# A change to a kernel

A Trainium2 kernel in Tile. Each change is traced through the code before it is run; then its result is given, and at the end why.

## The inputs

From the reference program:

~~~python
D_MODEL = 1024
BATCH = 1
SEQ = 512
DEPTH = 2
N_EVEN = (DEPTH + 1) // 2
N_ODD = DEPTH // 2
NORM_EPS = 1e-6
SSD_HEAD_DIM = 64
SSD_HEADS = 16
SSD_GROUPS = 2
SSD_HEADS_PER_GROUP = SSD_HEADS // SSD_GROUPS
SSD_STATE = 128
SSD_CHUNK = 128
CONV_WIDTH = 4
D_SSM = SSD_HEADS * SSD_HEAD_DIM
CONV_DIM = D_SSM + 2 * SSD_GROUPS * SSD_STATE
GLA_HEADS = 4
GLA_KEY_DIM = D_MODEL // 2
GLA_VAL_DIM = D_MODEL
GLA_HEAD_K = GLA_KEY_DIM // GLA_HEADS
GLA_HEAD_V = GLA_VAL_DIM // GLA_HEADS
GLA_GATE_RANK = 16
GLA_GATE_NORM = 16.0
GLA_CHUNK = 64
IN_SIZES = (D_SSM, CONV_DIM, SSD_HEADS, GLA_KEY_DIM, GLA_KEY_DIM, GLA_VAL_DIM, GLA_VAL_DIM, GLA_GATE_RANK)
IN_COLS = sum(IN_SIZES)
MIX_WIDTH = D_SSM + GLA_VAL_DIM
MLA_HEADS = 16
MLA_NOPE = 64
MLA_ROPE = 32
MLA_V = 64
MLA_Q_RANK = 384
MLA_KV_RANK = 256
ROPE_THETA = 10000.0
ATTN_BLOCK = 128
FFN_HIDDEN = -(-(8 * D_MODEL) // (3 * 256)) * 256
kernel_name = 'hybrid_ssd_gla_mla_trunk'
~~~

The reference program's inputs, by name, type and shape:

~~~text
x: float32 [1, 512, 1024]
mix_norm_even: float32 [1, 1024]
w_in_even: float32 [1, 1024, 5664]
conv_w: float32 [1, 4, 1536]
conv_b: float32 [1, 1536]
dt_bias: float32 [1, 16]
a_log: float32 [1, 16]
d_skip: float32 [1, 16]
ssd_norm: float32 [1, 1024]
gla_gk_w2: float32 [1, 16, 512]
gla_gk_b: float32 [1, 512]
gla_norm: float32 [1, 256]
w_out_even: float32 [1, 2048, 1024]
mix_norm_odd: float32 [1, 1024]
w_dqkv: float32 [1, 1024, 672]
q_lora_norm: float32 [1, 384]
w_uq: float32 [1, 384, 1536]
kv_lora_norm: float32 [1, 256]
w_ukv: float32 [1, 256, 2048]
q_nope_norm: float32 [1, 64]
q_rope_norm: float32 [1, 32]
k_nope_norm: float32 [1, 64]
k_rope_norm: float32 [1, 32]
w_o_mla: float32 [1, 1024, 1024]
ffn_norm: float32 [2, 1024]
w_gate: float32 [2, 1024, 2816]
w_up: float32 [2, 1024, 2816]
w_down: float32 [2, 2816, 1024]
~~~

## The kernel

This version passes the check below. Parts that the changes do not touch are left out, as marked.

~~~python
from contextlib import ExitStack
import concourse.bass as bass
import concourse.tile as tile
from concourse import mybir
from concourse.masks import make_identity
from concourse._compat import with_exitstack
F32 = mybir.dt.float32
F32R = mybir.dt.float32r
I32 = mybir.dt.int32
BF16 = mybir.dt.bfloat16
AF = mybir.ActivationFunctionType
ALU = mybir.AluOpType
AX = mybir.AxisListType
PSUM = bass.MemoryType.PSUM
DRAM = bass.MemoryType.DRAM
P = 128
T = 512
D = 1024
KD = 8
HID = 2816
KH = HID // P
EPS = 1e-6
AHEAD = 90
VALUES = (2, 3, 7)
SC = 4
NACC = 3
PROJ = (0, 2)
R0F = 7
PV = {}
# ... lines 30 to 37 left out
NPV = _n
@with_exitstack
def kernel_body(ctx: ExitStack, tc: tile.TileContext, A, yT, stop=99):
    nc = tc.nc
    V, S, G, E = nc.vector, nc.scalar, nc.gpsimd, nc.tensor
    const = ctx.enter_context(tc.tile_pool(name="const", bufs=1))
    res = ctx.enter_context(tc.tile_pool(name="res", bufs=1))
    wp = ctx.enter_context(tc.tile_pool(name="wp", bufs=3))
    pacc = ctx.enter_context(tc.tile_pool(name="pacc", bufs=NACC, space=PSUM))
    dpool = ctx.enter_context(tc.tile_pool(name="dpool", bufs=1, space=DRAM))
    cnt = [0]
    def nm(s):
        cnt[0] += 1
        return f"{s}_{cnt[0]}"
    def acc():
        return pacc.tile([P, T], F32, tag="acc", name=nm("acc"))
    phase = {}
    def open_phase(**tags):
        if phase:
            phase["pool"].__exit__(None, None, None)
        phase["pool"] = tc.tile_pool(name=nm("pph"), bufs=1, space=PSUM)
        phase["p"] = phase["pool"].__enter__()
        phase["tags"] = tags
    def aux(tag="st"):
        while isinstance(phase["tags"][tag], str):
            tag = phase["tags"][tag]
        return phase["p"].tile([P, T], F32, tag=tag, name=nm(tag), bufs=phase["tags"][tag])
    dtgk_raw = wp.tile([P, KD * P], F32, tag="wraw", name="dtgk_raw", bufs=2)[:, :KD * 48]
    nc.sync.dma_start(dtgk_raw.rearrange("p (k m) -> p k m", k=KD), A["w_dtgk"])
    X = []
    for c in range(KD):
        t = res.tile([P, T], F32, tag=f"x{c}", name=f"x{c}")
        nc.sync.dma_start(t, A["xT"][c * P:(c + 1) * P, :])
        X.append(t)
    pv = const.tile([P, NPV], F32, name="pv")
    nc.scalar.dma_start(pv, A["pv"])
    warm = const.tile([1, 1], F32, name="warm")
    V.memset(warm, 0.0)
    S.activation(warm, warm, AF.Square)
    idle = res.tile([P, T], BF16, tag="sq", name="idle", bufs=2)
    V.memset(idle, 0.0)
    ps = acc()
    for j in range(8):
        E.matmul(ps, idle[:, 0:P], idle, start=True, stop=True)
    def col(name, i=0, lo=0, hi=P):
        j = PV[name] + i
        return pv[lo:hi, j:j + 1]
    ident = const.tile([P, P], F32, name="ident")
    make_identity(nc, ident)
    ones = const.tile([P, 32], F32, name="ones")
    G.memset(ones, 1.0)
    ones_r = const.tile([P, P], F32R, name="ones_r")
    G.tensor_copy(ones_r, ones[:, 0:1].to_broadcast([P, P]))
    tri = const.tile([P, P], F32, name="tri")
    G.memset(tri, 1.0)
    G.affine_select(out=tri, in_=tri, compare_op=ALU.is_ge, fill=0.0, base=0,
                    pattern=[[1, P]], channel_multiplier=-1)
    tri_i = const.tile([P, P], I32, name="tri_i")
    G.memset(tri_i, 1)
    G.affine_select(out=tri_i, in_=tri_i, compare_op=ALU.is_ge, fill=0, base=0,
                    pattern=[[1, P]], channel_multiplier=-1)
    def split(raw_ap, th, tl, bufs, pool):
        hi = pool.tile([P, T], F32R, tag=th, name=nm(th), bufs=bufs)
        lo = pool.tile([P, T], F32R, tag=tl, name=nm(tl), bufs=bufs)
        S.copy(hi, raw_ap)
        V.tensor_tensor(lo, raw_ap, hi.bitcast(F32), ALU.subtract)
        return hi, lo
    def weight(src, kc, m):
        with tc.high_priority(offset=AHEAD):
            return weight_now(src, kc, m)
    def weight_now(src, kc, m):
        raw = wp.tile([P, KD * P], F32, tag="wraw", name=nm("wraw"), bufs=2)
        r = raw[:, :kc * m]
        nc.sync.dma_start(r.rearrange("p (k m) -> p k m", k=kc), src)
        return parts(r, kc, m)
    def parts(r, kc, m):
        hi = wp.tile([P, KD * P], F32R, tag="whi", name=nm("whi"))
        lo = wp.tile([P, KD * P], F32R, tag="wlo", name=nm("wlo"))
        S.copy(hi[:, :kc * m], r)
        V.tensor_tensor(lo[:, :kc * m], r, hi.bitcast(F32)[:, :kc * m], ALU.subtract)
        return (hi[:, :kc * m].rearrange("p (k m) -> p k m", k=kc),
                lo[:, :kc * m].rearrange("p (k m) -> p k m", k=kc))
    def mm3(out, ah, al, bh, bl, first, last):
        E.matmul(out, ah, bh, start=first, stop=False)
        E.matmul(out, ah, bl, start=False, stop=False)
        E.matmul(out, al, bh, start=False, stop=last)
    def dense(ps, w, xs):
        n = len(xs)
        for k, (xh, xl) in enumerate(xs):
            mm3(ps, w[0][:, k, :], w[1][:, k, :], xh, xl, k == 0, k == n - 1)
    def rsqrt(pool, m, shape, tag, ytag=""):
        h = pool.tile(shape, I32, tag=tag + "i", name=nm(tag + "i"), bufs=1)
        y = pool.tile(shape, F32, tag=tag + ytag + "y", name=nm(tag + "y"), bufs=1)
        t = pool.tile(shape, F32, tag=tag + "t", name=nm(tag + "t"), bufs=1)
        V.tensor_scalar(h, m.bitcast(I32), 1, None, ALU.logical_shift_right)
        V.tensor_scalar(y.bitcast(I32), h, -1.0, float(0x5F3759DF), ALU.mult, ALU.add)
        for _ in range(3):
            V.tensor_tensor(t, y, y, ALU.mult)
            V.scalar_tensor_tensor(t, m, -0.5, t, ALU.mult, ALU.mult)
            V.scalar_tensor_tensor(y, t, 1.5, y, ALU.add, ALU.mult)
        return y
    def rstd(ssq, n, pool, tag):
        hi = const.tile([P, T], F32R, tag="rsa", name=nm("rsa"))
        lo = const.tile([P, T], F32R, tag="rsb", name=nm("rsb"))
        S.copy(hi, ssq)
        V.tensor_tensor(lo, ssq, hi.bitcast(F32), ALU.subtract)
        ps = aux()
        E.matmul(ps, ones_r, hi, start=True, stop=False)
        E.matmul(ps, ones_r, lo, start=False, stop=True)
        m, t = ssq, const.tile([P, T], F32, tag="rsa", name=nm("rst"))
        R = pool.tile([P, T], F32, tag=tag, name=nm(tag), bufs=1)
        V.tensor_scalar(m, ps, 1.0 / n, EPS, ALU.mult, ALU.add)
        V.tensor_scalar(R.bitcast(I32), m.bitcast(I32), 1, None, ALU.logical_shift_right)
        V.tensor_scalar(R.bitcast(I32), R.bitcast(I32), -1.0, float(0x5F3759DF), ALU.mult, ALU.add)
        c0, c1, c = 1.87662431, -1.25214904, 0.375524917
        V.tensor_tensor(t, R, R, ALU.mult)
# ... lines 154 to 160 left out
    class Norm:
        def __init__(self, gain, off, pool=res):
            self.gain, self.off, self.pool = gain, off, pool
            self.parts = []
            self.ssq = None
        def add(self, c, later=False):
            x = X[c]
            hi = self.pool.tile([P, T], F32R, tag=f"xh{c}", name=nm("xh"))
            lo = self.pool.tile([P, T], F32R, tag=f"xl{c}", name=nm("xl"))
            g = col(self.gain, self.off + c)
            self.last = S.activation(hi, x, AF.Copy, scale=g)
            V.scalar_tensor_tensor(lo, x, g, hi.bitcast(F32), ALU.mult, ALU.subtract)
            self.parts.append((hi, lo))
            if not later:
                self.square(c)
        def square(self, c, behind=None):
            x = X[c]
            sq = res.tile([P, T], F32, tag="sq", name=nm("sq"), bufs=2)
            i = S.activation(sq, x, AF.Square)
            if behind is not None:
                tc.add_manual_dep(i.ins, behind.ins.name,
                                  mybir.DependencyInfo(mybir.DependencyClass.NoSync,
                                                       mybir.DependencyReason.DATA),
                                  reason="squares once all parts are split")
            if self.ssq is None:
                self.ssq = sq
            else:
                V.tensor_tensor(sq, self.ssq, sq, ALU.add)
                self.ssq = sq
        def done(self):
            self.R = rstd(self.ssq, D, res, "R")
            return self.R
    def tok_scalar(R):
        ps = aux()
        for c in range(4):
            E.transpose(ps[:, c * P:(c + 1) * P], R[:, c * P:(c + 1) * P], ident)
        r = const.tile([P, 4], F32, tag="rtok", name=nm("rtok"))
        V.tensor_copy(r, ps.rearrange("p (c x) -> p c x", c=4)[:, :, 0])
        return r
    def gate(pool, tag, ps, R, bufs):
        h = pool.tile([P, T], F32, tag="cva", name=nm(tag + "h"), bufs=2)
        V.scalar_tensor_tensor(h, ps, 0.5, R, ALU.mult, ALU.mult)
        t = pool.tile([P, T], F32, tag="cvt", name=nm(tag + "t"), bufs=2)
        S.activation(t, h, AF.Tanh)
        g = pool.tile([P, T], F32, tag=tag, name=nm(tag), bufs=bufs)
        V.scalar_tensor_tensor(g, t, 1.0, h, ALU.add, ALU.mult)
        return g
    open_phase(st=1, a1=1, a2=2)
    nrm = Norm("n_even", 0)
    w_dtgk = parts(dtgk_raw, KD, 48)
    for c in range(KD):
        nrm.add(c, later=True)
    for c in range(KD):
        nrm.square(c, nrm.last)
    R = nrm.done()
    xp = nrm.parts
    def out_round(r, parts, nxt=None):
        for m2 in range(4):
            w = weight(A["w_out"][r, m2], 4, 256)
            for j in range(2):
                m = 2 * m2 + j
                ps = acc()
                dense(ps, (w[0][:, :, j * P:(j + 1) * P], w[1][:, :, j * P:(j + 1) * P]), parts)
                V.tensor_tensor(X[m], X[m], ps, ALU.add)
                if nxt is not None:
                    nxt.add(m)
    ffn_norm = Norm("n_ffn", 0)
    mixp = tc.tile_pool(name="mixp", bufs=8)
    mix = mixp.__enter__()
    def to_parts(src):
        return split(src, "mxh", "mxl", 5, mix)
    with tc.tile_pool(name="gkp", bufs=1) as gkp:
        rtok = tok_scalar(R)
        ps = aux("a1")
        dense(ps[:48], w_dtgk, xp)
        dg = res.tile([P, T], F32, tag="sq", name="dg", bufs=2)
        V.tensor_tensor(dg[:48], ps[:48], R[:48], ALU.mult)
        gx = gkp.tile([80, T], F32R, name="gx")
        G.memset(gx.bitcast(I32), 0)
        S.copy(gx[32:48, :], dg[32:48, :])
        S.copy(gx[0:16, :], dg[32:48, :])
        V.tensor_tensor(gx[64:80, :], dg[32:48, :], gx[32:48, :].bitcast(F32), ALU.subtract)
        dtb = gkp.tile([P, 16], F32, name="dtb")
        nc.sync.dma_start(dtb, A["dt_bias"].partition_broadcast(P))
        alog = gkp.tile([P, 16], F32, name="alog")
        nc.sync.dma_start(alog, A["a_log"].partition_broadcast(P))
        ps = aux()
        for c in range(4):
            E.transpose(ps[:, 16 * c:16 * c + 16], dg[0:16, c * P:(c + 1) * P], ident[0:16, 0:16])
        dr = gkp.tile([P, 4, 16], F32, name="dr")
        V.tensor_tensor(dr, ps[:, :64].rearrange("p (c h) -> p c h", c=4),
                        dtb.unsqueeze(1).to_broadcast([P, 4, 16]), ALU.add)
        da = gkp.tile([P, 4, 16], F32, name="da")
        S.activation(da, dr, AF.Abs)
        S.activation(da, da, AF.Exp, scale=-1.0)
        db = gkp.tile([P, 4, 16], F32, name="db")
        V.tensor_scalar(db, da, 2.0, None, ALU.add)
        V.reciprocal(db, db)
        V.tensor_tensor(da, da, db, ALU.mult)
        V.tensor_tensor(db, da, da, ALU.mult)
        dp = gkp.tile([P, 4, 16], F32, name="dp")
        V.tensor_scalar(dp, db, 1.0 / 15, None, ALU.mult)
        for n in (13, 11, 9, 7, 5, 3):
            V.scalar_tensor_tensor(dp, dp, 1.0 / n, db, ALU.add, ALU.mult)
        V.scalar_tensor_tensor(dp, dp, 1.0, da, ALU.add, ALU.mult)
        V.tensor_scalar(dr, dr, 0.0, None, ALU.max)
        dt = gkp.tile([P, 4, 16], F32, name="dt")
        V.scalar_tensor_tensor(dt, dp, 2.0, dr, ALU.mult, ALU.add)
        av = gkp.tile([P, 16], F32, name="av")
        S.activation(av, alog, AF.Exp)
        at = gkp.tile([P, 4, 16], F32, name="at")
        V.scalar_tensor_tensor(at, dt, -1.0, av.unsqueeze(1).to_broadcast([P, 4, 16]),
                               ALU.mult, ALU.mult)
        ps = aux()
        for c in range(4):
            E.matmul(ps[:16, c * P:(c + 1) * P], at[:, c, :], tri, start=True, stop=True)
        acf = gkp.tile([16, T], F32, name="acf")
        V.tensor_copy(acf, ps[:16])
        acd = dpool.tile([16, T], F32, name="acd")
        nc.sync.dma_start(acd, acf)
        ps = aux()
        for c in range(4):
            E.transpose(ps[:, 16 * c:16 * c + 16], acf[:, c * P:(c + 1) * P], ident[0:16, 0:16])
        act = gkp.tile([P, 4, 16], F32, name="act")
        V.tensor_copy(act, ps[:, :64].rearrange("p (c h) -> p c h", c=4))
        with tc.tile_pool(name="ssd", bufs=2) as sp:
            cw = sp.tile([P, 60], F32, name="cw", bufs=1)
            j = PV["conv_w"]
            V.tensor_scalar(cw, pv[:, j:j + 60], 0.5, None, ALU.mult)
            def conv(i, tag, bufs, bank=acc):
# ... lines 291 to 293 left out
                xpad = sp.tile([P, T + 3], F32, tag="xpad", name=nm("xpad"))
                G.memset(xpad[:, 0:3], 0.0)
                V.tensor_tensor(xpad[:, 3:], ps, R, ALU.mult)
                a = sp.tile([P, T], F32, tag="cva", name=nm("cva"))
                S.activation(a, xpad[:, 3:], AF.Identity, bias=cw[:, 48 + i:49 + i],
                             scale=cw[:, 36 + i:37 + i])
                for k in range(3):
                    V.scalar_tensor_tensor(a, xpad[:, k:k + T], cw[:, 12 * k + i:12 * k + i + 1], a,
                                           ALU.mult, ALU.add)
                t = sp.tile([P, T], F32, tag="cvt", name=nm("cvt"))
                S.activation(t, a, AF.Tanh)
                o = sp.tile([P, T], F32, tag=tag, name=nm(tag), bufs=bufs)
                V.scalar_tensor_tensor(o, t, 1.0, a, ALU.add, ALU.mult)
                return o
            def group(g):
                bank = (lambda: aux("a2")) if g == 0 else acc
                bT = conv(8 + g, "bT", 1, bank)
                cT = conv(10 + g, "cT", 2, bank)
                ps = aux("a1")
                for c in range(4):
                    E.matmul(ps[:, c * P:(c + 1) * P], bT[:, c * P:(c + 1) * P],
                             cT[:, c * P:(c + 1) * P], start=True, stop=True)
                cb = sp.tile([P, 4, P], F32, tag="cb", name=nm("cb"), bufs=1)
                V.tensor_tensor(cb, ps.rearrange("p (c l) -> p c l", c=4),
                                tri.unsqueeze(1).to_broadcast([P, 4, P]), ALU.mult)
                ps = aux("a1")
                for c in range(3):
                    E.transpose(ps[:, c * P:(c + 1) * P], bT[:, c * P:(c + 1) * P], ident)
                btok = sp.tile([P, 3, P], F32, tag="btok", name=nm("btok"), bufs=1)
                S.copy(btok, ps[:, :3 * P].rearrange("p (c l) -> p c l", c=3))
                return cb, cT, btok
            def z_gate(f):
                w = weight(A["w_z"][f], KD, P)
                ps = acc()
                dense(ps, w, xp)
                return gate(sp, "z", ps, R, 2)
            def core(f, xs, zg, cb, cT, btok):
                acb = sp.tile([P, 2, T], F32, tag="acb", name=nm("acb"))
                nc.sync.dma_start(acb, acd[2 * f:2 * f + 2, :].partition_broadcast(P))
                last = acb.rearrange("p h (c l) -> p c h l", c=4)[:, :, :, P - 1]
                te = sp.tile([P, 3, 2], F32, tag="te", name=nm("te"))
                V.tensor_tensor(te, last[:, 0:3, :], act[:, 0:3, 2 * f:2 * f + 2], ALU.subtract)
                S.activation(te, te, AF.Exp)
                cd = sp.tile([P, 2, 2], F32, tag="cd", name=nm("cd"))
                S.activation(cd, last[:, 1:3, :], AF.Exp)
                mt = sp.tile([P, 2, 4, P], F32, tag="mt", name=nm("mt"))
                for h in range(2):
                    for c in range(4):
                        S.activation(mt[:, h, c, :], acb[:, h, c * P:(c + 1) * P], AF.Relu, scale=-1.0,
                                     bias=act[:, c, 2 * f + h:2 * f + h + 1])
                S.activation(mt, mt, AF.Exp, scale=-1.0)
                for h in range(2):
                    V.tensor_tensor(mt[:, h], mt[:, h], cb, ALU.mult)
                ea = sp.tile([P, 3 * P], F32, tag="ea", name=nm("ea"))
                for h in range(2):
                    S.activation(ea[64 * h:64 * h + 64, :], acb[64 * h:64 * h + 64, h, P:], AF.Exp)
                ps = aux("a1")
                for c in range(4):
                    E.transpose(ps[:, c * P:(c + 1) * P], xs[:, c * P:(c + 1) * P], ident)
                xdt = sp.tile([P, 4, 2, 64], F32, tag="xdt", name=nm("xdt"))
                V.tensor_tensor(xdt, ps.rearrange("p (c h e) -> p c h e", c=4, h=2),
                                dt[:, :, 2 * f:2 * f + 2].unsqueeze(3).to_broadcast([P, 4, 2, 64]),
                                ALU.mult)
                xde = sp.tile([P, 3, 2, 64], F32, tag="xde", name=nm("xde"), bufs=1)
                V.tensor_tensor(xde, xdt[:, 0:3], te.unsqueeze(3).to_broadcast([P, 3, 2, 64]),
                                ALU.mult)
                pst = aux("a2")
                for c in range(3):
                    E.matmul(pst[:, c * P:(c + 1) * P], btok[:, c, :],
                             xde[:, c].rearrange("p h e -> p (h e)"), start=True, stop=True)
                hs = sp.tile([P, 3, P], F32, tag="hs", name=nm("hs"), bufs=1)
                S.copy(hs[:, 0, :], pst[:, 0:P])
                for c in (1, 2):
                    for h in range(2):
                        V.scalar_tensor_tensor(hs[:, c, 64 * h:64 * h + 64],
# ... lines 369 to 371 left out
                                               ALU.mult, ALU.add)
                pd = aux("a2")
                for c in range(4):
                    for h in range(2):
                        E.matmul(pd[64 * h:64 * h + 64, c * P:(c + 1) * P], xdt[:, c, h, :],
                                 mt[:, h, c, :], start=True, stop=True)
                po = aux("a2")
                for c in range(3):
                    E.matmul(po[:, c * P:(c + 1) * P], hs[:, c, :], cT[:, (c + 1) * P:(c + 2) * P],
                             start=True, stop=True)
                y = sp.tile([P, T], F32, tag="y", name=nm("y"), bufs=5)
                V.scalar_tensor_tensor(y, xs, col("d_skip", f), pd, ALU.mult, ALU.add)
                V.tensor_tensor(ea, po[:, :3 * P], ea, ALU.mult)
                V.tensor_tensor(y[:, P:], y[:, P:], ea, ALU.add)
                V.tensor_tensor(y, y, zg, ALU.mult)
                return y
            def group_norm(g, ys, ssq):
                Rg = rstd(ssq, 512, sp, "Rg")
                parts = []
                for j, y in enumerate(ys):
                    V.scalar_tensor_tensor(y, y, col("ssd_norm", 4 * g + j), Rg, ALU.mult, ALU.mult)
                    parts.append(to_parts(y))
                return parts
            vt = {}
            def values(h):
                wv = [weight(A["w_v"][h, j], 4, 256) for j in range(2)]
                v = gkp.tile([P, 4, 256], F32, name=f"v{h}")
                for i in range(4):
                    ps = acc()
                    for k in range(KD):
                        wh, wl = wv[k // 4]
                        xh, xl = xp[k]
                        mm3(ps[:, :256], xh[:, i * P:(i + 1) * P], xl[:, i * P:(i + 1) * P],
                            wh[:, k % 4, :], wl[:, k % 4, :], k == 0, k == KD - 1)
                    S.activation(v[:, i, :], ps[:, :256], AF.Copy, scale=rtok[:, i:i + 1])
                vt[h] = v
            rounds = []
            for f in range(8):
                g = f // 4
                if f % 4 == 0:
                    bc = group(g)
                    ys, ssq = [], None
                xs = conv(f, "xs", 3)
                zg = z_gate(f)
                if f == R0F:
                    out_round(0, rounds[0])
                if f in VALUES:
                    values(VALUES.index(f))
                y = core(f, xs, zg, *bc)
                ys.append(y)
                sq = res.tile([P, T], F32, tag="sq", name=nm("ysq"), bufs=2)
                S.activation(sq, y, AF.Square)
                if ssq is not None:
                    V.tensor_tensor(sq, ssq, sq, ALU.add)
                ssq = sq
                if f % 4 == 3:
                    rounds.append(group_norm(g, ys, ssq))
            values(3)
        with tc.tile_pool(name="gla", bufs=2) as gp:
            rmask = gp.tile([P, T], F32, name="rmask", bufs=1)
            G.memset(rmask, 1.0)
            G.memset(rmask.rearrange("p (c j) -> p c j", c=8)[:, :, 0:1], 0.0)
            gw = gp.tile([80, T], F32R, name="gw", bufs=1)
            G.memset(gw.bitcast(I32), 0)
            w2 = res.tile([P, T], F32, tag="sq", name="w2", bufs=2)
            wt = res.tile([P, T], F32R, tag="sq", name="wt", bufs=2)
            for j in (0, 32, 64):
                nc.scalar.dma_start(w2[j:j + 16, :], A["gk_w2"])
            S.copy(wt[0:16, :], w2[0:16, :])
            V.tensor_tensor(gw[0:16, :], w2[0:16, :], wt[0:16, :].bitcast(F32), ALU.subtract)
            for j in (32, 64):
                S.copy(gw[j:j + 16, :], w2[j:j + 16, :])
            ga = gp.tile([P, 4, T], F32, name="ga", bufs=1)
            gm = gp.tile([P, 4, T], F32, name="gm", bufs=1)
            for h in range(4):
                ps = aux()
                E.matmul(ps, gw[:, h * P:(h + 1) * P], gx, start=True, stop=True)
                S.activation(ga[:, h, :], ps, AF.Abs, bias=col("gk_b", h))
                V.tensor_scalar(gm[:, h, :], ps, col("gk_b", h), 0.0, ALU.add, ALU.min)
            S.activation(ga, ga, AF.Exp, scale=-1.0)
            S.activation(ga, ga, AF.Ln, bias=1.0)
            V.tensor_tensor(gm, gm, ga, ALU.subtract)
            for h in range(4):
                V.tensor_tensor_scan(gm[:, h, :], rmask, gm[:, h, :], 0.0, ALU.mult, ALU.add)
            gcum = gm
            scb = []
            for j in range(2):
                t = gp.tile([P, 4, P], F32, name=f"sc{j}", bufs=1)
                G.memset(t, 0.0)
                scb.append(t)
            def inner(h, after_dense=None):
                v = vt[h]
                gc = gcum[:, h, :]
                gc8 = gc.rearrange("p (c j) -> p c j", c=8)
                el = gp.tile([P, 8], F32, tag="el", name=nm("el"))
                S.activation(el, gc8[:, :, 63], AF.Exp, scale=1.0 / 16)
                el2 = el.rearrange("p (r two) -> p r two", two=2)
                w = weight(A["w_q"][h], KD, P)
                ps = acc()
                dense(ps, w, xp)
                e1 = gp.tile([P, T], F32, tag="e1", name=nm("e1"))
                S.activation(e1, gc, AF.Exp, scale=1.0 / 16)
                qd = gp.tile([P, T], F32, tag="qd", name=nm("qd"))
                V.scalar_tensor_tensor(qd, ps, P ** -0.5, R, ALU.mult, ALU.mult)
                V.tensor_tensor(qd, qd, e1, ALU.mult)
                qp = gp.tile([P, 4, 2, 64], F32, tag="qp", name=nm("qp"))
                qd4 = qd.rearrange("p (r two j) -> p r two j", r=4, two=2)
                S.copy(qp[:, :, 0, :], qd4[:, :, 0, :])
                V.tensor_tensor(qp[:, :, 1, :], qd4[:, :, 1, :],
                                el2[:, :, 0:1].to_broadcast([P, 4, 64]), ALU.mult)
                w = weight(A["w_k"][h], KD, P)
                ps = acc()
                dense(ps, w, xp)
                kr = gp.tile([P, T], F32, tag="kr", name=nm("kr"))
                V.tensor_tensor(kr, ps, R, ALU.mult)
                e2 = gp.tile([P, T], F32, tag="e1", name=nm("e1"))
                S.activation(e2, gc, AF.Exp, scale=-1.0 / 16)
                ki = gp.tile([P, T], F32, tag="ki", name=nm("ki"))
                V.tensor_tensor(ki, kr, e2, ALU.mult)
                e3 = gp.tile([P, T], F32, tag="e1", name=nm("e3"))
                V.tensor_tensor(e3.rearrange("p (c j) -> p c j", c=8),
                                gc8[:, :, 63:64].to_broadcast([P, 8, 64]), gc8, ALU.subtract)
                S.activation(e3, e3, AF.Exp, scale=1.0 / 16)
                ke = kr
                V.tensor_tensor(ke, kr, e3, ALU.mult)
                kp = gp.tile([P, 4, 2, 64], F32, tag="kp", name=nm("kp"))
                ke4 = ke.rearrange("p (r two j) -> p r two j", r=4, two=2)
                V.tensor_tensor(kp[:, :, 0, :], ke4[:, :, 0, :],
                                el2[:, :, 1:2].to_broadcast([P, 4, 64]), ALU.mult)
                S.copy(kp[:, :, 1, :], ke4[:, :, 1, :])
                if after_dense is not None:
                    after_dense()
                ps = aux("a1")
                for r in range(4):
                    a, b, d = r * P, r * P + 64, r * P + P
                    E.matmul(ps[0:64, a:b], ki[:, a:b], qd[:, a:b], start=True, stop=True)
                    E.matmul(ps[64:P, b:d], ki[:, b:d], qd[:, b:d], start=True, stop=True)
                    E.matmul(ps[0:64, b:d], ke[:, a:b], qd[:, b:d], start=True, stop=True)
                sc = scb[h % 2]
                ps4 = ps.rearrange("p (r q) -> p r q", r=4)
                V.copy_predicated(sc[0:64], tri_i[0:64].unsqueeze(1).to_broadcast([64, 4, P]), ps4[0:64])
                V.copy_predicated(sc[64:P, :, 64:P],
                                  tri_i[64:P, 64:P].unsqueeze(1).to_broadcast([64, 4, 64]),
                                  ps4[64:P, :, 64:P])
                ps = aux("a1")
                for r in range(3):
                    E.transpose(ps[:, r * P:(r + 1) * P], kp[:, r].rearrange("p two j -> p (two j)"), ident)
                kt = gp.tile([P, 3, P], F32, tag="kt", name=nm("kt"), bufs=1)
                S.copy(kt, ps[:, :3 * P].rearrange("p (r d) -> p r d", r=3))
                ed = gp.tile([P, 4], F32, tag="ed", name=nm("ed"))
                V.tensor_tensor(ed, el2[:, :, 0], el2[:, :, 1], ALU.mult)
                st = gp.tile([P, 3, 256], F32, tag="st", name=nm("st"), bufs=1)
                for r in range(3):
                    ps = aux("a2")
                    E.matmul(ps[:, :256], kt[:, r, :], v[:, r, :], start=True, stop=True)
                    if r == 0:
                        S.copy(st[:, 0, :], ps[:, :256])
                    else:
                        V.scalar_tensor_tensor(st[:, r, :], st[:, r - 1, :], ed[:, r:r + 1], ps[:, :256],
                                               ALU.mult, ALU.add)
                os, ssq = [], None
                for e in range(2):
                    ps = aux("a2")
                    for r in range(4):
                        o = ps[:, r * P:(r + 1) * P]
                        E.matmul(o, v[:, r, e * P:(e + 1) * P], sc[:, r, :], start=True, stop=(r == 0))
                        if r:
                            E.matmul(o, st[:, r - 1, e * P:(e + 1) * P],
                                     qp[:, r].rearrange("p two j -> p (two j)"), start=False, stop=True)
                    o = gp.tile([P, T], F32, tag="o", name=nm("o"), bufs=4)
                    S.copy(o, ps)
                    os.append(o)
                    sq = res.tile([P, T], F32, tag="sq", name=nm("osq"), bufs=2)
                    S.activation(sq, o, AF.Square)
                    if e:
                        V.tensor_tensor(sq, sq, ssq, ALU.add)
                    ssq = sq
                Ro = rstd(ssq, 256, gp, "Ro")
                for e in range(2):
                    V.scalar_tensor_tensor(os[e], os[e], col("gla_norm", e), Ro, ALU.mult, ALU.mult)
                return os
            def outer(h, os):
                parts = []
                for e in range(2):
                    w = weight(A["w_g"][2 * h + e], KD, P)
                    ps = acc()
                    dense(ps, w, xp)
                    gg = gate(gp, "g", ps, R, 1)
                    V.tensor_tensor(os[e], os[e], gg, ALU.mult)
                    parts.append(to_parts(os[e]))
                return parts
            o0 = inner(0, lambda: out_round(1, rounds[1]))
            o1 = inner(1)
            p01 = outer(0, o0)
            o2 = inner(2)
            p01 += outer(1, o1)
            o3 = inner(3)
            p23 = outer(2, o2)
            out_round(2, p01)
            p23 += outer(3, o3)
            out_round(3, p23, ffn_norm)
    mixp.__exit__(None, None, None)
    def ffn(layer, norm, nxt, held):
        open_phase(st=1)
        R = norm.done()
        xp = norm.parts
        with tc.tile_pool(name="ffn", bufs=2) as fp:
            hid = []
            for c in range(KH):
# ... lines 581 to 586 left out
                g = fp.tile([P, T], F32, tag="fg", name=nm("fg"))
                V.tensor_tensor(g, pg, R, ALU.mult)
                S.activation(g, g, AF.Silu)
                u = fp.tile([P, T], F32, tag="fu", name=nm("fu"))
                V.tensor_tensor(u, pu, R, ALU.mult)
                V.tensor_tensor(u, u, g, ALU.mult)
                if c < held:
                    hid.append(split(u, f"xh{c}", f"xl{c}", 1, res))
                else:
                    hid.append(split(u, "fhh", "fhl", KH - held, fp))
            for m in range(KD):
                ps = acc()
                k0 = 0
                for j, n in enumerate((8, 8, 6)):
                    w = weight(A["w_down"][layer, m][:, k0:k0 + n, :], n, P)
                    for k in range(n):
# ... lines 603 to 611 left out
    if stop <= 1:
        phase["pool"].__exit__(None, None, None)
        return
    open_phase(sco=2, ptr=2, po=1, st="sco")
    R = mla_norm.done()
    xp = mla_norm.parts
    with tc.tile_pool(name="mla", bufs=2) as mp, tc.tile_pool(name="mla1", bufs=1) as m1:
        r1 = tok_scalar(R)
        tabs = []
        for who in ("q", "k"):
            gr = m1.tile([P, 32], F32, name="gr" + who)
            nc.scalar.dma_start(gr, A[who + "_rope_norm"].partition_broadcast(P))
            cs = m1.tile([P, 2, 4, 32], F32, name="cs" + who)
            nc.scalar.dma_start(cs, A["rope"])
            V.tensor_tensor(cs[:, 0], cs[:, 0], gr.unsqueeze(1).to_broadcast([P, 4, 32]), ALU.mult)
            V.tensor_tensor(cs[:, 1, :, 0:16], cs[:, 1, :, 0:16],
                            gr[:, 16:32].unsqueeze(1).to_broadcast([P, 4, 16]), ALU.mult)
            V.tensor_tensor(cs[:, 1, :, 16:32], cs[:, 1, :, 16:32],
                            gr[:, 0:16].unsqueeze(1).to_broadcast([P, 4, 16]), ALU.mult)
            tabs.append(cs)
        am = m1.tile([P, T], F32, name="am")
        G.memset(am, 0.0)
        G.affine_select(out=am[:, 3 * P:], in_=am[:, 3 * P:], compare_op=ALU.is_ge, fill=-1e30, base=0,
                        pattern=[[-1, P]], channel_multiplier=1)
        wkr = wp.tile([P, KD * P], F32, tag="wraw", name="wkr", bufs=2)
        wkr = wkr[:, :KD * 32].rearrange("p (k m) -> p k m", k=KD)
        nc.sync.dma_start(wkr, A["w_kr"])
        w3 = wp.tile([P, KD * P], F32R, tag="whi", name="w3")
        w3 = w3[:, :KD * 96].rearrange("p (k j m) -> p k j m", k=KD, j=3)
        for j in range(2):
            S.copy(w3[:, :, j, :], wkr)
        V.tensor_tensor(w3[:, :, 2, :], wkr, w3[:, :, 0, :].bitcast(F32), ALU.subtract)
        ps = acc()
        for k, (xh, xl) in enumerate(xp):
            wk = w3[:, k].rearrange("p j m -> p (j m)")
            E.matmul(ps[:96], wk, xh, start=(k == 0), stop=False)
            E.matmul(ps[:96], wk, xl, start=False, stop=(k == KD - 1))
        krr = m1.tile([32, T], F32, name="krr")
        S.copy(krr, ps[64:96])
        V.tensor_tensor(krr, ps[:32], krr, ALU.add)
        lora, cf = {}, {}
        for who, n0, n in (("q", 0, 3), ("kv", 3, 2)):
            lora[who], ssq = [], None
            for c in range(n):
# ... lines 656 to 658 left out
                hi = m1.tile([P, T], F32R, name=nm("lh"))
                lo = m1.tile([P, T], F32R, name=nm("ll"))
                g = col(who + "_lora", c)
                S.activation(hi, ps, AF.Copy, scale=g)
                V.scalar_tensor_tensor(lo, ps, g, hi.bitcast(F32), ALU.mult, ALU.subtract)
                lora[who].append((hi, lo))
                sq = res.tile([P, T], F32, tag="sq", name=nm("lsq"), bufs=2)
                S.activation(sq, ps, AF.Square)
                if ssq is not None:
                    V.tensor_tensor(sq, sq, ssq, ALU.add)
                ssq = sq
            ps = aux()
            for i in range(4):
                E.matmul(ps[:, i:i + 1], ssq[:, i * P:(i + 1) * P], ones[:, 0:1], start=True, stop=True)
            lm = m1.tile([P, 4], F32, tag="lm", name=nm("lm"))
            V.scalar_tensor_tensor(lm, ps[:, 0:4], 1.0 / (n * P), r1, ALU.mult, ALU.mult)
# ... lines 675 to 679 left out
        def rope(dst, src, tab, shape):
            h = shape[2]
            ra = tab[:, 0].unsqueeze(2).to_broadcast(shape)
            rb = tab[:, 1].unsqueeze(2).to_broadcast(shape)
            t = mp.tile(shape, F32, tag=f"rt{h}", name=nm("rt"), bufs=1)
            V.tensor_tensor(t[:, :, :, 0:16], src[:, :, :, 16:32], rb[:, :, :, 0:16], ALU.mult)
            V.tensor_tensor(t[:, :, :, 16:32], src[:, :, :, 0:16], rb[:, :, :, 16:32], ALU.mult)
            V.tensor_tensor(dst, src, ra, ALU.mult)
            V.tensor_tensor(dst, dst, t, ALU.add)
        ps = aux()
        for i in range(4):
            E.transpose(ps[:, 32 * i:32 * i + 32], krr[:, i * P:(i + 1) * P], ident[0:32, 0:32])
        kt = m1.tile([P, 4, 1, 32], F32, name="krtok")
        V.tensor_tensor(kt[:, :, 0, :], ps[:, :P].rearrange("p (i r) -> p i r", i=4),
                        r1.unsqueeze(2).to_broadcast([P, 4, 32]), ALU.mult)
        ksq = m1.tile([P, 4, 32], F32, name="krsq")
        V.tensor_tensor(ksq, kt[:, :, 0, :], kt[:, :, 0, :], ALU.mult)
        km = m1.tile([P, 4], F32, tag="lm", name="krm")
        V.tensor_reduce(km, ksq, AX.X, ALU.add)
        V.tensor_scalar(km, km, 1.0 / 32, EPS, ALU.mult, ALU.add)
        kf = rsqrt(m1, km, [P, 4], "lr", "kr")
        V.tensor_tensor(kt[:, :, 0, :], kt[:, :, 0, :], kf.unsqueeze(2).to_broadcast([P, 4, 32]), ALU.mult)
        kro = m1.tile([P, 4, 1, 32], F32, name="kro")
        rope(kro, kt, tabs[1], [P, 4, 1, 32])
        ps = aux()
        for i in range(4):
            E.transpose(ps[0:32, i * P:(i + 1) * P], kro[:, i, 0, :], ident)
        NK = 4
        kT = []
        for j in range(NK):
            t = m1.tile([96, T], F32, name=f"kT{j}")
# ... lines 711 to 715 left out
        scale = 96 ** -0.5
        oparts = []
        def project(g):
            qs = mp.tile([P, 4, 4, 96], F32, tag="qs", name=nm("qs"))
# ... lines 720 to 730 left out
            ks = mp.tile([P, 4, 4, 64], F32, tag="ks", name=nm("ks"))
            v = mp.tile([P, 4, 4, 64], F32, tag="v", name=nm("v"), bufs=3)
# ... lines 733 to 741 left out
            sq = mp.tile([P, 16, 96], F32, tag="sq", name=nm("sq"), bufs=1)
            st = mp.tile([P, 3, 16], F32, tag="st", name=nm("st"))
# ... lines 744 to 754 left out
            rr = mp.tile([P, 16, 32], F32, tag="rr", name=nm("rr"), bufs=1)
# ... lines 756 to 761 left out
        def prepare(g, hp, qs, ks, v):
# ... lines 763 to 774 left out
            for j in range(2):
# ... lines 776 to 778 left out
                qT = mp.tile([96, T], F32, tag="qT", name=nm("qT"), bufs=4)
# ... lines 780 to 782 left out
        def attend(g, hp, v, kts, qts):
            pts = [mp.tile([P, 13 * P], F32, tag="pt", name=nm("pt"), bufs=3) for _ in range(2)]
            last = None
            for b in range(4):
                n = (b + 1) * P
                mx = mp.tile([P, 2], F32, tag="mx", name=nm("mx"), bufs=SC)
                sm = mp.tile([P, 2], F32, tag="sm", name=nm("sm"), bufs=SC)
                scs = []
                for j in range(2):
                    ps = aux("sco")
                    E.matmul(ps[:, :n], qts[j][:, b * P:(b + 1) * P], kts[j][:, :n], start=True, stop=True)
                    sc = mp.tile([P, T], F32, tag="sc", name=nm("sc"), bufs=SC)
# ... lines 795 to 811 left out
            for kb in range(4):
                for j in range(2):
                    mm = E.matmul(po[64 * j:64 * j + 64, kb * P:], v[:, kb, 2 * hp + j, :],
                                  pts[j][:, kb * T:kb * T + T - kb * P], start=(kb == 0), stop=(kb == 3))
                    if kb == 0 and j == 0:
                        tc.add_manual_dep(mm.ins, last.ins.name,
# ... lines 818 to 822 left out
        def o_round(r, nxt=None):
            for m2 in range(4):
                w = weight(A["w_o"][r, m2], 4, 256)
                for j in range(2):
                    m = 2 * m2 + j
                    ps = acc()
                    dense(ps, (w[0][:, :, j * P:(j + 1) * P], w[1][:, :, j * P:(j + 1) * P]),
                          oparts[4 * r:4 * r + 4])
                    V.tensor_tensor(X[m], X[m], ps, ALU.add)
                    if nxt is not None:
                        nxt.add(m)
# ... lines 834 to 845 left out
    with tc.tile_pool(name="xw2", bufs=1) as xw2:
# ... lines 847 to 854 left out
    def pieces(w, kc, m):
        return np.ascontiguousarray(w.reshape(kc, P, -1, m).transpose(2, 1, 0, 3))
# ... lines 857 to 877 left out
    def cols(vec):
        return vec.reshape(-1, P).T
# ... lines 880 to 900 left out
def kernel(**inputs):
# ... lines 902 to 908 left out
    for name, a in laid.items():
        arrays[f"in_{name}_dram"] = a
        args[name] = nc.dram_tensor(f"in_{name}_dram", a.shape, mybir.dt.from_np(a.dtype), kind="ExternalInput").ap()
    out = nc.dram_tensor("out_0_dram", (D, T), F32, kind="ExternalOutput").ap()
# ... lines 913 to 918 left out
~~~

## The check

Each version is built for the chip and then run in the instruction-level simulator with its race detector on. The run must end, and the outputs must be finite and agree with the reference within bounds. A version can fail by a data race, a semaphore race, a deadlock, NaN or inf, wrong values, a read of memory that it has not written, or a refusal by the build. The simulator fills memory that was never written with NaN and refuses most reads of bytes that still belong to an earlier tile. Tile gives a tile its slot at its first write; tiles of one tag take their slots in the order in which the code first writes them, while other ready work may be reordered; a deadlock over slots is found when the kernel is built.

## Change 1, to the kernel above

~~~diff
--- before.py
+++ after.py
@@ -173,9 +173,9 @@
             self.parts.append((hi, lo))
             if not later:
                 self.square(c)
-        def square(self, c, behind=None):
+        def square(self, c, behind=None, pool=res, bufs=2):
             x = X[c]
-            sq = res.tile([P, T], F32, tag="sq", name=nm("sq"), bufs=2)
+            sq = pool.tile([P, T], F32, tag="sq", name=nm("sq"), bufs=bufs)
             i = S.activation(sq, x, AF.Square)
             if behind is not None:
                 tc.add_manual_dep(i.ins, behind.ins.name,
@@ -210,9 +210,10 @@
     w_dtgk = parts(dtgk_raw, KD, 48)
     for c in range(KD):
         nrm.add(c, later=True)
-    for c in range(KD):
-        nrm.square(c, nrm.last)
-    R = nrm.done()
+    with tc.tile_pool(name="sq0", bufs=4) as sq0:
+        for c in range(KD):
+            nrm.square(c, nrm.last, sq0, 4)
+        R = nrm.done()
     xp = nrm.parts
     def out_round(r, parts, nxt=None):
         for m2 in range(4):
@@ -254,18 +255,20 @@
         S.activation(da, dr, AF.Abs)
         S.activation(da, da, AF.Exp, scale=-1.0)
         db = gkp.tile([P, 4, 16], F32, name="db")
-        V.tensor_scalar(db, da, 2.0, None, ALU.add)
+        G.tensor_scalar(db, da, 2.0, None, ALU.add)
         V.reciprocal(db, db)
-        V.tensor_tensor(da, da, db, ALU.mult)
-        V.tensor_tensor(db, da, da, ALU.mult)
+        G.tensor_tensor(da, da, db, ALU.mult)
+        G.tensor_tensor(db, da, da, ALU.mult)
         dp = gkp.tile([P, 4, 16], F32, name="dp")
-        V.tensor_scalar(dp, db, 1.0 / 15, None, ALU.mult)
+        G.tensor_scalar(dp, db, 1.0 / 15, None, ALU.mult)
         for n in (13, 11, 9, 7, 5, 3):
-            V.scalar_tensor_tensor(dp, dp, 1.0 / n, db, ALU.add, ALU.mult)
-        V.scalar_tensor_tensor(dp, dp, 1.0, da, ALU.add, ALU.mult)
-        V.tensor_scalar(dr, dr, 0.0, None, ALU.max)
+            G.tensor_scalar(dp, dp, 1.0 / n, None, ALU.add)
+            G.tensor_tensor(dp, dp, db, ALU.mult)
+        G.tensor_scalar(dp, dp, 1.0, 2.0, ALU.add, ALU.mult)
+        G.tensor_tensor(dp, dp, da, ALU.mult)
+        G.tensor_scalar(dr, dr, 0.0, None, ALU.max)
         dt = gkp.tile([P, 4, 16], F32, name="dt")
-        V.scalar_tensor_tensor(dt, dp, 2.0, dr, ALU.mult, ALU.add)
+        G.tensor_tensor(dt, dp, dr, ALU.add)
         av = gkp.tile([P, 16], F32, name="av")
         S.activation(av, alog, AF.Exp)
         at = gkp.tile([P, 4, 16], F32, name="at")
@@ -274,7 +277,7 @@
         ps = aux()
         for c in range(4):
             E.matmul(ps[:16, c * P:(c + 1) * P], at[:, c, :], tri, start=True, stop=True)
-        acf = gkp.tile([16, T], F32, name="acf")
+        acf = res.tile([P, T], F32, tag="sq", name="acf", bufs=2)[:16]
         V.tensor_copy(acf, ps[:16])
         acd = dpool.tile([16, T], F32, name="acd")
         nc.sync.dma_start(acd, acf)
@@ -393,9 +396,9 @@
                     parts.append(to_parts(y))
                 return parts
             vt = {}
-            def values(h):
+            def values(h, pool=gkp):
                 wv = [weight(A["w_v"][h, j], 4, 256) for j in range(2)]
-                v = gkp.tile([P, 4, 256], F32, name=f"v{h}")
+                v = pool.tile([P, 4, 256], F32, name=f"v{h}", bufs=1)
                 for i in range(4):
                     ps = acc()
                     for k in range(KD):
@@ -405,6 +408,33 @@
                             wh[:, k % 4, :], wl[:, k % 4, :], k == 0, k == KD - 1)
                     S.activation(v[:, i, :], ps[:, :256], AF.Copy, scale=rtok[:, i:i + 1])
                 vt[h] = v
+            gm = gkp.tile([P, 4, T], F32, name="gm")
+            def gates():
+                gw = sp.tile([80, T], F32R, tag="cvt", name="gw")
+                G.memset(gw.bitcast(I32), 0)
+                w2 = res.tile([P, T], F32, tag="sq", name="w2", bufs=2)
+                wt = res.tile([P, T], F32R, tag="sq", name="wt", bufs=2)
+                for j in (0, 32, 64):
+                    nc.scalar.dma_start(w2[j:j + 16, :], A["gk_w2"])
+                S.copy(wt[0:16, :], w2[0:16, :])
+                V.tensor_tensor(gw[0:16, :], w2[0:16, :], wt[0:16, :].bitcast(F32), ALU.subtract)
+                for j in (32, 64):
+                    S.copy(gw[j:j + 16, :], w2[j:j + 16, :])
+                for h0 in (0, 2):
+                    gas = []
+                    for h in (h0, h0 + 1):
+                        ps = aux()
+                        E.matmul(ps, gw[:, h * P:(h + 1) * P], gx, start=True, stop=True)
+                        ga = res.tile([P, T], F32, tag="sq", name=nm("ga"), bufs=2)
+                        S.activation(ga, ps, AF.Abs, bias=col("gk_b", h))
+                        V.tensor_scalar(gm[:, h, :], ps, col("gk_b", h), 0.0, ALU.add, ALU.min)
+                        gas.append(ga)
+                    for ga in gas:
+                        S.activation(ga, ga, AF.Exp, scale=-1.0)
+                    for ga in gas:
+                        S.activation(ga, ga, AF.Ln, bias=1.0)
+                    for j, ga in enumerate(gas):
+                        G.tensor_tensor(gm[:, h0 + j, :], gm[:, h0 + j, :], ga, ALU.subtract)
             rounds = []
             for f in range(8):
                 g = f // 4
@@ -426,31 +456,12 @@
                 ssq = sq
                 if f % 4 == 3:
                     rounds.append(group_norm(g, ys, ssq))
-            values(3)
+                if f == 3:
+                    gates()
         with tc.tile_pool(name="gla", bufs=2) as gp:
             rmask = gp.tile([P, T], F32, name="rmask", bufs=1)
             G.memset(rmask, 1.0)
             G.memset(rmask.rearrange("p (c j) -> p c j", c=8)[:, :, 0:1], 0.0)
-            gw = gp.tile([80, T], F32R, name="gw", bufs=1)
-            G.memset(gw.bitcast(I32), 0)
-            w2 = res.tile([P, T], F32, tag="sq", name="w2", bufs=2)
-            wt = res.tile([P, T], F32R, tag="sq", name="wt", bufs=2)
-            for j in (0, 32, 64):
-                nc.scalar.dma_start(w2[j:j + 16, :], A["gk_w2"])
-            S.copy(wt[0:16, :], w2[0:16, :])
-            V.tensor_tensor(gw[0:16, :], w2[0:16, :], wt[0:16, :].bitcast(F32), ALU.subtract)
-            for j in (32, 64):
-                S.copy(gw[j:j + 16, :], w2[j:j + 16, :])
-            ga = gp.tile([P, 4, T], F32, name="ga", bufs=1)
-            gm = gp.tile([P, 4, T], F32, name="gm", bufs=1)
-            for h in range(4):
-                ps = aux()
-                E.matmul(ps, gw[:, h * P:(h + 1) * P], gx, start=True, stop=True)
-                S.activation(ga[:, h, :], ps, AF.Abs, bias=col("gk_b", h))
-                V.tensor_scalar(gm[:, h, :], ps, col("gk_b", h), 0.0, ALU.add, ALU.min)
-            S.activation(ga, ga, AF.Exp, scale=-1.0)
-            S.activation(ga, ga, AF.Ln, bias=1.0)
-            V.tensor_tensor(gm, gm, ga, ALU.subtract)
             for h in range(4):
                 V.tensor_tensor_scan(gm[:, h, :], rmask, gm[:, h, :], 0.0, ALU.mult, ALU.add)
             gcum = gm
@@ -561,6 +572,7 @@
                     parts.append(to_parts(os[e]))
                 return parts
             o0 = inner(0, lambda: out_round(1, rounds[1]))
+            values(3, gp)
             o1 = inner(1)
             p01 = outer(0, o0)
             o2 = inner(2)
~~~

### Trace

1. The diff in order.
 - `Norm.square` gains `pool=res, bufs=2`; the first norm's squares and its `done()` move into a pool `sq0` with four 2 KiB slots.
 - The softplus chain on `da`, `db`, `dp`, `dr`, `dt` moves from `V` to `G`, with fused ops split.
 - `acf` leaves `gkp` for a `[:16]` slice of a `res` tile of tag `sq`.
 - `values` takes a pool and passes `bufs=1`. `gm` is now in `gkp`.
 - New `gates()`: `gw` in tag `cvt` of `sp`, `w2`, `wt` and four `ga` tiles in tag `sq`, PSUM tag `st`. It is called after `f == 3`.
 - The old gate block and `values(3)` leave; `values(3, gp)` follows `inner(0)`.

2. Could the squares lose their tile when `sq0` closes? `with` covers `R = nrm.done()`. Trip c=0: sq0 holds `ssq`. c=1: a second slot, `V.tensor_tensor(sq, self.ssq, sq, ALU.add)`, and the first is free. c=7 takes the fourth slot again after the tile of c=3 has been released. `rstd` takes the last `ssq` as `m` and overwrites it, while `R` itself is in `res`. Some lines of `rstd` are left out, but its result `R` comes from its `pool` argument. `self.ssq` is not used after `done()`. Other callers, through `add`, get the defaults: `res` and 2. What reuses the space later is ordered behind the tile's release.

3. Is every moved op legal on GpSimd? The Trainium skill's GPSIMD page says that the engine has no PSUM access. `dr`, `da`, `db`, `dp`, `dt` are all `gkp` SBUF tiles; the one op that reads `ps` into `dr` stays on `V`. In `gates`, `G.tensor_tensor` reads `gm` and `ga`, SBUF both, while `V.tensor_scalar(gm..., ps, ...)` and the `Abs` keep the PSUM reads. `scalar_tensor_tensor` is not issued on `G`. Reciprocal stays on `V`.

4. Does the arithmetic hold? Old loop: `dp = (dp + 1/n) * db`. New: an add of `1.0 / n`, then a multiply by `db`, the same. Old end: `(dp+1)*da`, then `*2 + dr`. New: `(dp+1)*2`, times `da`, plus `dr`. Doubling is exact, so even the rounding barely moves. `db` is 2+da, its reciprocal multiplies `da`, then `db = da*da`: same order. `G`'s max on `dr` comes after `Abs` has read it, a WAR between ScalarE and GpSimd that is tracked from tile accesses.

5. That page also warns that consecutive Pool instructions do not order its cores when one reads partitions another core wrote. Each op here reads and writes the same 128 partitions, elementwise, so core k meets only its own 16. V-to-G handovers (`reciprocal` between two G ops) get waits from the tile dependencies.

6. `acf` in tag `sq`. First writes in `res`: `idle`, `dg`, then `acf`. `idle` is last read by the eight warm matmuls, so its slot frees, and `acf` never needs `dg` gone. `acf` has three users: `V.tensor_copy(acf, ps[:16])`, the DMA to `acd`, four transposes of `acf[:, ...]`. Only rows 0-15 are written and only those read. The next `sq` tile, `ysq` at f=0, waits for `dg`, and f=1 waits for `acf`, DMA read included. No wait runs backward.

7. `gates` slots. At f=3, `ysq3` is the live sum and `ysq2` is free after the add. `group_norm` precedes and consumes `ysq3` in `rstd`. `w2` takes one slot, `wt` the other. Readers of `w2`: copy to `wt`, the subtract, two copies to `gw`. Then ga0 takes the slot of `w2`, ga1 that of `wt`. First pair: Abs, Exp, Ln, G subtract for h=0,1. ga2 waits for the h=0 subtract, which waits only on Ln and on V's write of `gm[:, 0]`, all earlier in code. ga3 likewise. `ysq4` waits for ga2. Is there a cycle through PSUM `st`, one buffer? ps of h=2 needs both readers of ps h=1, which need ga1's slot, already released by `wt`. Two `ga` live at once equals two slots: it closes, tightly.

8. `gw` in `cvt`: `[80, T]` F32R is 2048 bytes, as the other `cvt` tiles. It stays until the h=3 matmul; nobody in `gates` asks for `cvt`, and the tanh tiles afterwards have the other slot and then this one. Contents: memset of all 80 rows, then rows 0-15, 32-47 and 64-79. The `w2` rows read, 0-15, 32-47 and 64-79, are exactly those that the three DMAs write. `gx` was written in `gkp` and is still open.

9. `gm`: does the scan read what it used to? For h0=0 rows h=0,1 and for h0=2 rows h=2,3 are set to min(x+b,0) minus ln(1+exp(-|x+b|)). All four are done once, since `f == 3` occurs once. `rmask` still exists in `gp`. `gm` is a name in the body's scope and visible to `gcum`.

10. `v3`: first read in `inner(3)` through `vt[3]`. `values(3, gp)` runs after `inner(0)`, with `xp`, `rtok` and `weight` still live. VALUES (2, 3, 7) give 0, 1, 2 before that. Two weights are held against three `whi` slots, as in the other calls. In `gp` no other tile is called `v3`.

11. Space during `ssd`, bytes per partition.
 - const: 6336 plus `pv`; lines for `NPV` are left out, and about 128 columns give 512: 6848.
 - res: X 16384, xh/xl 32768, sq 4096, R 2048: 55296.
 - wp: 8192 + 12288 + 12288 = 32768. mix: 20480.
 - gkp: gx 2048, small tiles 1984, v0-v2 12288, gm 8192: 24512.
 - sp: cw 256, xpad 4160, cva 4096, cvt 4096, xs 6144, bT 2048, cT 4096, cb 2048, btok 1536, z 4096, acb 8192, te and cd 128, mt 8192, ea 3072, xdt 4096, xde 1536, hs 1536, y 10240, Rg 2048: 71616.

 Sum 211520, against about 208 KiB in the skill's SBUF page: about 1,300 left. The growth is 8192 - 4096 - 2048 = 2048. In `gla`, `gw`, `ga`, `gm` leave 18432 and v3 adds 4096, so that peak falls. `sq0` is open before mix and gkp.

12. Weighing. The narrowest places are the space in `ssd`, with the `NPV` lines unseen, and the two-slot `sq` rotation in `gates`. The riskiest new access is ga0's write over `w2`, closed by the `gw` copies standing ahead of it and by the release dependency. No fault was reached; the forecast is a pass.

Verdict before the run: it passes the check (chance of passing: 86 in 100).

### Result

The version passed the check.

## Why change 1 passed

A near version was refused by the build:

~~~text
ValueError: I-269: Engine Pool is invalid for TensorScalarPtr instruction. Must be DVE. A scalar_tensor_tensor runs only on the Vector engine (DVE), and the compiler refuses the program. Use nc.vector.scalar_tensor_tensor
  line 924, in kernel: kernel_body(tc, args, out)
  line 265, in kernel_body: G.scalar_tensor_tensor(dp, dp, 1.0 / n, db, ALU.add, ALU.mult)
~~~

From that version to this one:

~~~diff
--- before.py
+++ after.py
@@ -263,13 +263,15 @@
         G.tensor_scalar(dp, db, 1.0 / 15, None, ALU.mult)
         for n in (13, 11, 9, 7, 5, 3):
-            G.scalar_tensor_tensor(dp, dp, 1.0 / n, db, ALU.add, ALU.mult)
-        G.scalar_tensor_tensor(dp, dp, 1.0, da, ALU.add, ALU.mult)
+            G.tensor_scalar(dp, dp, 1.0 / n, None, ALU.add)
+            G.tensor_tensor(dp, dp, db, ALU.mult)
+        G.tensor_scalar(dp, dp, 1.0, 2.0, ALU.add, ALU.mult)
+        G.tensor_tensor(dp, dp, da, ALU.mult)
         G.tensor_scalar(dr, dr, 0.0, None, ALU.max)
         dt = gkp.tile([P, 4, 16], F32, name="dt")
-        G.scalar_tensor_tensor(dt, dp, 2.0, dr, ALU.mult, ALU.add)
+        G.tensor_tensor(dt, dp, dr, ALU.add)
         av = gkp.tile([P, 16], F32, name="av")
         S.activation(av, alog, AF.Exp)
         at = gkp.tile([P, 4, 16], F32, name="at")
-        G.scalar_tensor_tensor(at, dt, -1.0, av.unsqueeze(1).to_broadcast([P, 4, 16]),
+        V.scalar_tensor_tensor(at, dt, -1.0, av.unsqueeze(1).to_broadcast([P, 4, 16]),
                                ALU.mult, ALU.mult)
         ps = aux()
@@ -455,5 +457,5 @@
                 if f % 4 == 3:
                     rounds.append(group_norm(g, ys, ssq))
-                if f == 4:
+                if f == 3:
                     gates()
         with tc.tile_pool(name="gla", bufs=2) as gp:
~~~

The easiest place to break was the engine of the softplus chain. The near version wrote `G.scalar_tensor_tensor(dp, dp, 1.0 / n, db, ALU.add, ALU.mult)`, and the build refused that line: by the message, a `scalar_tensor_tensor` runs only on the Vector engine. This version splits it into `G.tensor_scalar(dp, dp, 1.0 / n, None, ALU.add)` and `G.tensor_tensor(dp, dp, db, ALU.mult)`. It folds the factor 2.0 into the step before the multiply by `da`, and leaves `at` on `V.scalar_tensor_tensor`. The arithmetic is unchanged, and all these operands are SBUF tiles starting at partition 0, so each Pool core keeps its own 16 partitions.

The second place is `if f == 3:`. There `group_norm` has already consumed the running sum in tag `sq`, so both slots can go to `w2` and `wt`. With the near version's `f == 4`, the sum of f=4 would hold one slot until the add at f=5, which stands later in the code. `wt` would then have no slot, likely a deadlock over slots at build. This was not run: the near version was refused earlier. That rule comes from the stated slot behaviour and `bufs=2`. The four `ga` tiles go through the two slots in pairs, each pair ended by its `G.tensor_tensor` subtract.

On a chip. No chip run of this version is shown, and a pass in the simulator leaves that open.

The trace in hindsight. The forecast was right. Steps 3 and 7 decided it. Step 3 notes that `scalar_tensor_tensor` is not issued on `G`, but rests the legality of the moved ops on memory access and does not give the rule that the message states. Step 7 shows the running sum consumed before `gates`, which is what `f == 3` secures. Recounted, step 11 gives 211520 bytes against about 208 KiB, about 1,300 left, and a growth of 2048; it guessed the `pv` width, and the pass settles that the whole fits. Step 7's pairing of `ga0` with the slot of `w2` is an assumption: `wt` has its last reader earlier, so its slot may free first. Steps 2 and 11 touched left-out lines.

To carry over. When an elementwise chain moves from the Vector engine to GpSimd, check each instruction kind for that engine, `scalar_tensor_tensor` above all, as well as its operands' memory. When a helper takes both slots of a shared tag, check that no running sum still holds one at the call.
